# A change to a kernel

A Trainium2 kernel in raw Bass. Each change is traced through the code before it is run; then its result is given, and at the end why.

## The inputs

From the reference program:

~~~python
D_MODEL = 1024
BATCH = 1
SEQ = 512
DEPTH = 2
CHUNK = 64
EPS = 1e-6
ROPE_THETA = 10000.0
MASK_VALUE = -1e30
A_HEADS = 8
A_KV_HEADS = 2
A_HEAD_DIM = 64
A_WIDTH = A_HEADS * A_HEAD_DIM
A_KV_WIDTH = A_KV_HEADS * A_HEAD_DIM
WINDOW = 128
WINDOW_CHUNKS = WINDOW // CHUNK
B_GROUPS = 8
B_GROUP_DIM = 64
B_WIDTH = B_GROUPS * B_GROUP_DIM
B_BLOCK = 128
C_HEADS = 4
C_KEY_DIM = 128
C_VAL_DIM = 128
C_WIDTH = C_HEADS * C_KEY_DIM
N_BRANCH = 3
BRANCH_WIDTH = 512
IN_SIZES = (A_WIDTH, A_KV_WIDTH, A_KV_WIDTH, A_WIDTH,
            B_WIDTH, B_WIDTH, B_WIDTH,
            C_WIDTH, C_WIDTH, C_WIDTH, C_WIDTH,
            N_BRANCH * D_MODEL)
IN_WIDTH = sum(IN_SIZES)
SPLIT_IDX = tuple(int(i) for i in np.cumsum(IN_SIZES)[:-1])
kernel_name = "hybrid_swa_gmlp_hgrn2_block"
_drawn_inputs = setup_inputs
def setup_inputs(seed: int = 0) -> dict:
    key = jax.random.key(seed)
    ks = jax.random.split(key, 16)
    f32 = jnp.float32
    x = jax.random.normal(ks[0], (BATCH, SEQ, D_MODEL), f32)
    offsets = jax.random.randint(ks[1], (BATCH, 1), 0, 1024, dtype=jnp.int32)
    positions = (offsets + jnp.arange(SEQ, dtype=jnp.int32)[None, :]).astype(jnp.int32)
    w_in = jax.random.normal(ks[2], (DEPTH, D_MODEL, IN_WIDTH), f32) * D_MODEL ** -0.5
    b_merge = jax.random.normal(ks[3], (DEPTH, N_BRANCH, D_MODEL), f32) * 0.1
    w_branch = jax.random.normal(ks[4], (DEPTH, N_BRANCH, BRANCH_WIDTH, D_MODEL), f32) * BRANCH_WIDTH ** -0.5
    w_out = jax.random.normal(ks[5], (DEPTH, D_MODEL, D_MODEL), f32) * (0.5 * D_MODEL ** -0.5)
    norm_g = 1.0 + 0.05 * jax.random.normal(ks[6], (DEPTH, D_MODEL), f32)
    final_g = 1.0 + 0.05 * jax.random.normal(ks[7], (D_MODEL,), f32)
    attn_sinks = 0.5 * jax.random.normal(ks[8], (DEPTH, A_HEADS), f32)
    sp_w = jax.random.normal(ks[9], (DEPTH, B_GROUPS, B_BLOCK, B_BLOCK), f32) * (0.5 * B_BLOCK ** -0.5)
    sp_b = 1.0 + 0.1 * jax.random.normal(ks[10], (DEPTH, B_GROUPS, B_BLOCK), f32)
    sp_ln_g = 1.0 + 0.05 * jax.random.normal(ks[11], (DEPTH, B_WIDTH), f32)
    sp_ln_b = 0.05 * jax.random.normal(ks[12], (DEPTH, B_WIDTH), f32)
    hgrn_lb = jax.random.normal(ks[13], (DEPTH, C_WIDTH), f32)
    hgrn_norm_g = 1.0 + 0.05 * jax.random.normal(ks[14], (DEPTH, C_WIDTH), f32)
    return {"x": x, "positions": positions, "w_in": w_in, "b_merge": b_merge,
            "w_branch": w_branch, "w_out": w_out, "norm_g": norm_g, "final_g": final_g,
            "attn_sinks": attn_sinks, "sp_w": sp_w, "sp_b": sp_b, "sp_ln_g": sp_ln_g,
            "sp_ln_b": sp_ln_b, "hgrn_lb": hgrn_lb, "hgrn_norm_g": hgrn_norm_g}
def setup_inputs(seed=0):
    import zlib
    import numpy as np
    out = dict(_drawn_inputs(seed))
    spreads = {}
    factors = {'b_merge': 5.188,
     'attn_sinks': 62.35,
     'sp_b': 3.819,
     'sp_ln_g': 21.896,
     'sp_ln_b': 22.33,
     'hgrn_norm_g': 5.009}
    for name, (base, spread) in spreads.items():
        noise = np.random.default_rng([zlib.crc32(name.encode()), seed]).standard_normal(out[name].shape)
        drawn = base * np.exp(spread * noise) if base else spread * noise
        out[name] = __import__('jax').numpy.asarray(drawn.astype(out[name].dtype))
    for name, factor in factors.items():
        out[name] = (out[name] * factor).astype(out[name].dtype)
    return out
~~~

## The kernel

This version passes the check below. Parts that the changes do not touch are left out, as marked.

~~~python
from contextlib import ExitStack
import numpy as np
import concourse.bass as bass
from concourse import mybir
DEPTH, T, D = 2, 512, 1024
P = 128
KT = D // P
TB = T // P
A_HEADS, HD = 8, 64
EPS = 1e-6
ROPE_THETA = 10000.0
MASK_VALUE = -1e30
# ... lines 13 to 16 left out
UNITS = ([("kv", 0), ("q", 0), ("q", 1)]
# ... lines 18 to 20 left out
         + [(k, i - (k == "mix")) for i in range(13) for k in ("merge", "mix") if 0 <= i - (k == "mix") < 12]
         + [("out", o) for o in range(4)])
NU = len(UNITS)
# ... lines 24 to 26 left out
FIRST = {UNITS[u]: n for n, (u, t) in enumerate(JOBS) if t == 0}
# ... lines 28 to 37 left out
BY_VECTOR = ("cf", "cq", "ag", "bu", "bg", "cg", "merge", "mix", "out")
# ... lines 39 to 56 left out
LAST_OUT = 2 * NU - 4
# ... lines 58 to 78 left out
def build(nc, x, positions, w_in, b_merge, w_branch, w_out, norm_g, final_g, attn_sinks, sp_w, sp_b,
# ... lines 80 to 87 left out
    with ctx:
# ... lines 89 to 100 left out
        WLO = at("w_lo", [P, RB, KT * UC], r_raw, f32r)
# ... lines 102 to 156 left out
        assert DEPTH == 2
# ... lines 158 to 183 left out
        OUTH = at("out_high", [P, TB, T], r_raw)
        FGB = at("final_g_rows", [P, D], r_cos)
        SQD = at("squares", [P, T], r_sg)
        ID = CST[:, 0:P]
        FREQ, SIGN2 = (CST[:, P + MASKS + c:P + MASKS + c + 1] for c in (0, 1))
        def mask(lev):
            return CST[:, P + 4 * lev:P + 4 * (lev + 1)].bitcast(mybir.dt.uint8)
        MASK4 = CST[:, P:P + 8].bitcast(mybir.dt.uint8)
        def vectors(layer):
            return (VL[:, layer, 8:32], *(VL[:, layer, c:c + 4] for c in (32, 36, 40, 44)))
        SQL, SQH, SQB, RO = (small[:, c:c + 4] for c in (96, 100, 104, 108))
        PJ = [ctx.enter_context(nc.psum_tensor(f"pj{b}", [P, T], f32)) for b in range(NJP)]
        M = [ctx.enter_context(nc.psum_tensor(f"mx{b}", [P, T], f32)) for b in range(5)]
        def sem(name):
            return ctx.enter_context(nc.semaphore(name))
        PER_LAYER = dict(
            side_in=16 * 5, pj_done=NJ, act_evac=sum(e == "a" for e, _ in EVAC_NO),
            vec_evac=sum(e == "v" for e, _ in EVAC_NO), norm_sum=1, rstd_ready=1, vT_done=1, va_ready=1, clamped=2,
            vb_ready=1, sg_ready=len(SG_JOBS), gm_ready=24, rope_done=5, k_swapped=1, scores_done=4, negmax_ready=4,
            exp_done=4, probs_ready=4, pT_done=4, pT_evac=4, pv_done=4, oa_evac=4, first_zero=1, sig_ready=2,
            logf_ready=2, c_keys=2, diff_done=2 * LEVELS + 4, decay_ready=2 * LEVELS + 4, ops_ready=2 * LEVELS + 2,
            lev_done=2 * LEVELS + 2, at_evac=2 * LEVELS + 2, khat_ready=2, khT_done=2, khT_evac=2, upd_done=2,
            state_ready=2, oc_done=2, oc_root=2, oc_scaled=2, ocT_done=2, oc_ready=2, wT_in=16, wT_ready=1,
            ln_stats=1, ln_rstd=1, ln_scaled=1, gv_ready=1, sv_done=4, gated=len(SG_JOBS), br_hi=len(GATE_JOBS),
            br_lo=len(GATE_JOBS), y_full=KT, y_hi=KT, y_lo=KT, pool_step=1)
        per_layer = {}
        def lsem(name):
            s = sem(name)
            per_layer[s.num] = PER_LAYER[name]
            return s
        def counted(layer):
            return lambda s, v: layer * per_layer[s.num] + v
        raw_in = [sem(f"raw_in{b}") for b in range(RB)]
        rawx_in = [sem(f"rawx_in{o}") for o in range(2)]
        w_hi, w_lo, w_lo_vec = sem("w_hi"), sem("w_lo"), sem("w_lo_vec")
        vec_step, act_step = sem("vec_step"), sem("act_step")
        side_in = lsem("side_in")
        pj_done = lsem("pj_done")
        act_evac, vec_evac = lsem("act_evac"), lsem("vec_evac")
        norm_sum, rstd_ready = lsem("norm_sum"), lsem("rstd_ready")
        vT_done, va_ready = lsem("vT_done"), lsem("va_ready")
        clamped, vb_ready, sg_ready, gm_ready = (
            lsem(n) for n in ("clamped", "vb_ready", "sg_ready", "gm_ready"))
        pool_step = lsem("pool_step")
        rope_done, k_swapped = lsem("rope_done"), lsem("k_swapped")
        scores_done, negmax_ready, exp_done = lsem("scores_done"), lsem("negmax_ready"), lsem("exp_done")
        probs_ready, pT_done, pT_evac, pv_done = lsem("probs_ready"), lsem("pT_done"), lsem("pT_evac"), lsem("pv_done")
        oa_evac, first_zero = lsem("oa_evac"), lsem("first_zero")
        sig_ready, logf_ready = lsem("sig_ready"), lsem("logf_ready")
        c_keys = lsem("c_keys")
        diff_done, decay_ready, ops_ready = lsem("diff_done"), lsem("decay_ready"), lsem("ops_ready")
        lev_done, at_evac = lsem("lev_done"), lsem("at_evac")
        khat_ready, khT_done, khT_evac = lsem("khat_ready"), lsem("khT_done"), lsem("khT_evac")
        upd_done, state_ready, oc_done = lsem("upd_done"), lsem("state_ready"), lsem("oc_done")
        oc_root, oc_scaled, ocT_done, oc_ready = (lsem(n) for n in ("oc_root", "oc_scaled", "ocT_done", "oc_ready"))
        wT_in, wT_ready = lsem("wT_in"), lsem("wT_ready")
        ln_stats, ln_rstd, ln_scaled, gv_ready = lsem("ln_stats"), lsem("ln_rstd"), lsem("ln_scaled"), lsem("gv_ready")
        sv_done = lsem("sv_done")
        gated, br_hi, br_lo = lsem("gated"), lsem("br_hi"), lsem("br_lo")
        y_full, y_hi, y_lo = lsem("y_full"), lsem("y_hi"), lsem("y_lo")
        sq_ready, ss_added = sem("sq_ready"), sem("ss_added")
        xg_hi, xg_lo = sem("xg_hi"), sem("xg_lo")
        ss_ready = sem("ss_ready")
        x_in = [sem(f"x_in{j}") for j in range(KT // 2)]
        norm_in, vec_in, cst_in, pos_in = sem("norm_in"), sem("vec_in"), sem("cst_in"), sem("pos_in")
        first_in = [sem(f"first_in{q}") for q in range(2)]
        quarter_hi, quarter_lo = sem("quarter_hi"), sem("quarter_lo")
        fill_done, xT_done, xT_evac = sem("fill_done"), sem("xT_done"), sem("xT_evac")
        pro_step = sem("pro_step")
        p_half, p_turns = sem("p_half"), sem("p_turns")
        normT_done, p_norm, p_vec = sem("normT_done"), sem("p_norm"), sem("p_vec")
        p_bounds = sem("p_bounds")
        p_ms, p_root, p_rstd, p_diag = sem("p_ms"), sem("p_root"), sem("p_rstd"), sem("p_diag")
        vecT_done, p_diff, p_exp, p_trig, p_sin = sem("vecT_done"), sem("p_diff"), sem("p_exp"), sem("p_trig"), sem("p_sin")
        fg_in = sem("fg_in")
        o_done, o_sq, o_base, o_gain, o_rstd = (sem(n) for n in ("o_done", "o_sq", "o_base", "o_gain", "o_rstd"))
        xk_done, xk_evac, o_sum, o_root = sem("xk_done"), sem("xk_evac"), sem("o_sum"), sem("o_root")
        o_low, o_high, out_sent = sem("o_low"), sem("o_high"), sem("out_sent")
        magic = 1.5 * 2.0 ** 23
        two_pi = 2.0 * np.pi
        c1 = 6.28125
        c2 = float(np.float32(np.round((two_pi - c1) * 2.0 ** 21) / 2.0 ** 21))
        c3 = float(np.float32(two_pi - c1 - c2))
        def level_ops(p, lev):
            return HK[p] if lev == LEVELS - 1 else XL[lev % 2]
        def level_bank(lev):
            return (M[3][:, 0:T // 2], M[3][:, T // 2:T], M[4][:, 0:T // 2], M[4][:, T // 2:T], M[3][:, 0:T // 2])[lev]
        def out_bank(j):
            return (M[0:4] + PJ + M[4:])[j]
        def bank_of(n):
            return M[n] if n < 2 else PJ[n % NJP]
        def evacuated(eng, n, layer):
            which, value = EVAC_NO[n]
            s = act_evac if which == "a" else vec_evac
            eng.wait_ge(s, counted(layer)(s, value))
        def slot(v):
            return None if v in (LAST_OUT, LAST_OUT + 1) else (v - 2 * (v > LAST_OUT)) % RB
        def loads(v):
            return 16 * sum(slot(w) == slot(v) for w in range(v + 1))
        def jobs_to(v):
            return v // NU * NJ + JOBS_TO[v % NU]
        def hi_turn(v):
            layer, u = divmod(v, NU)
            return layer * (NU - len(ASIDE)) + u - sum(a < u for a in ASIDE)
        def hi_of(v):
            if v % NU in ASIDE:
                return WHX[ASIDE.index(v % NU)][:, :]
            return WHI[:, hi_turn(v) % WB, :]
        def hi_user(v):
            return max(w for w in range(v) if w % NU not in ASIDE and hi_turn(w) == hi_turn(v) - WB)
        def raw_of(v):
            return RAW[:, slot(v), :] if slot(v) is not None else RAWX[v - LAST_OUT][:, :]
        def unit_load(v):
            layer, u = divmod(v, NU)
            kind, i = UNITS[u]
            def w(col, n):
                return w_in[layer, :, col:col + n].rearrange("(k p) c -> p k c", p=P)
            buf = raw_of(v).rearrange("p (k c) -> p k c", c=UC)
            if kind == "mix":
                p, n = divmod(i, 3)
                rows = w_branch[layer, n, :, p * UC:(p + 1) * UC]
                return (buf[:, 0:4, :], rows.rearrange("(k p) c -> p k c", p=P))
            if kind == "out":
                return (buf, w_out[layer, :, i * UC:(i + 1) * UC].rearrange("(k p) c -> p k c", p=P))
            if kind == "kv":
                return (buf, w(AK, 2 * P))
            if kind == "merge":
                p, n = divmod(i, 3)
                return (buf, w(MG + n * D + p * UC, UC))
            if kind in ("ci", "bv"):
                c0 = CI if kind == "ci" else BV
                rows = w_in[layer, i * T:(i + 1) * T, c0:c0 + T]
# ... lines 316 to 318 left out
        def rows_of(v, half):
            kn = 4 if UNITS[v % NU][0] == "mix" else KT
# ... lines 321 to 324 left out
        def hi_part(v, half):
            k, c = rows_of(v, half)
            if v >= LAST_OUT:
                o = v - LAST_OUT
                return WOH[o // 2][:, k, o % 2 * UC:o % 2 * UC + UC]
            return hi_of(v).rearrange("p (k c) -> p k c", c=UC)[:, k, c]
        def lo_part(v, half):
            k, c = rows_of(v, half)
            if v >= LAST_OUT:
                o = v - LAST_OUT
                return WOL[o // 2][:, k, o % 2 * UC:o % 2 * UC + UC]
            return WLO[:, slot(v), :].rearrange("p (k c) -> p k c", c=UC)[:, k, c]
        def load_weights(eng, v):
            if slot(v) is None:
                eng.dma_start(*unit_load(v)).then_inc(rawx_in[v - LAST_OUT], 16)
            else:
                eng.dma_start(*unit_load(v)).then_inc(raw_in[slot(v)], 16)
        def weights_in(eng, v):
            if slot(v) is None:
                eng.wait_ge(rawx_in[v - LAST_OUT], 16)
# ... lines 345 to 353 left out
        def _(sp):
# ... lines 355 to 377 left out
            for v in range(RB, DEPTH * NU):
                if v == LAST_OUT:
                    sp.wait_ge(state_ready, counted(1)(state_ready, 2))
                elif v == LAST_OUT + 1:
                    sp.wait_ge(pj_done, NJ + JOBS_TO[UNITS.index(("mix", 9))])
# ... lines 383 to 393 left out
                if v == LAST_OUT - NU // 2:
# ... lines 395 to 404 left out
        def _(pe):
# ... lines 406 to 432 left out
            def program(layer):
                upto = counted(layer)
                def operands(n):
# ... lines 436 to 439 left out
                    if kind == "mix":
# ... lines 441 to 444 left out
                def claim(n, layer):
# ... lines 446 to 448 left out
                    elif t == 0:
                        pe.wait_ge(w_lo, layer * NU + u + 1)
                        pe.wait_ge(w_lo_vec, layer * NU + u + 1)
# ... lines 452 to 457 left out
                def project_both(n, layer):
                    claim(n, layer)
                    claim(n + 1, layer)
                    for k in range(KT):
                        if n == 0 and layer == 0:
# ... lines 463 to 467 left out
                            if k == KT // 4:
                                pe.wait_ge(w_lo, 1)
                            if k == KT // 2:
                                pe.wait_ge(w_lo_vec, 1)
# ... lines 472 to 482 left out
                def project(n, layer):
# ... lines 484 to 487 left out
                    if kind in ("ci", "bv"):
                        first = layer * NU + u - i
                        tok = slice((2 * i + t) * P, (2 * i + t + 1) * P)
                        for k in range(KT):
                            v = first + k // 4
                            if n == FIRST[(kind, 0)] and k == 4:
                                pe.wait_ge(w_lo, v + 1)
                                pe.wait_ge(w_lo_vec, v + 1)
# ... lines 496 to 500 left out
                    if kind == "mix" and i < 3 and t == 0:
# ... lines 502 to 614 left out
                            b = slice(tb * P, (tb + 1) * P)
                            last = pe.matmul(M[3 + hh][:, b], AT[:, hh, b], VC[:, tb, h * P:(h + 1) * P],
                                             start=True, stop=(tb == 0))
                            if tb > 0:
                                last = pe.matmul(M[3 + hh][:, b], QC[p][:, hh, b], ST[:, hh, tb - 1, :],
                                                 start=False, stop=True)
                    last.then_inc(oc_done, 1)
                def transpose_heads(p):
                    pe.wait_ge(oc_scaled, upto(oc_scaled, p + 1))
                    for hh in range(2):
                        for tb in range(TB):
                            b = slice(tb * P, (tb + 1) * P)
                            last = pe.transpose(M[3 + hh][:, b], AT[:, hh, b], ID)
                    last.then_inc(ocT_done, 1)
                def spatial(ct):
                    if ct == 0:
                        pe.wait_ge(wT_ready, upto(wT_ready, 1))
                        pe.wait_ge(gv_ready, upto(gv_ready, 1))
                        pe.wait_ge(oa_evac, upto(oa_evac, 4))
                    if ct == 3:
                        pe.wait_ge(gated, upto(gated, SG_JOBS.index(FIRST[("bu", 0)]) + 1))
                    bank = M[ct % 3]
                    for nb in range(TB):
                        for g in range(2):
                            c = (2 * ct + g) * HD
                            last = pe.matmul(bank[g * HD:(g + 1) * HD, nb * P:(nb + 1) * P], GV[:, nb, c:c + HD],
                                             WT[:, 2 * ct + g, :], start=True, stop=True)
                    last.then_inc(sv_done, 1)
                def x_to_tokens(j):
                    half, tb = divmod(j, TB)
                    if j == 0:
                        pe.wait_ge(gated, upto(gated, SG_JOBS.index(FIRST[("bu", 1)] + 1) + 1))
                    if j >= 2:
                        pe.wait_ge(xk_evac, j - 1)
                    for c in range(4):
                        last = pe.transpose(M[j % 2][:, c * P:(c + 1) * P],
                                            XT[:, 4 * half + c, tb * P:(tb + 1) * P], ID)
                    last.then_inc(xk_done, 1)
                hooks = {n: [] for n in range(NJ)}
                if layer == DEPTH - 1:
                    for j in range(2 * TB):
                        hooks[X_BACK + 3 * j].append((x_to_tokens, j))
                hooks[V_JOB + 2].append((transpose_values,))
                for j in range(4):
                    hooks[ATTN + 2 + 3 * j].append((transpose_probs, j))
                    hooks[ATTN + 3 + 3 * j].append((attend, j))
                for j in range(4):
                    hooks[ATTN + 3 * j].append((scores, j))
                for p, at_ in enumerate(STEPS):
                    hooks[at_["first"]].append((diagonal, p))
                    for lev in (0, 1):
                        hooks[at_["first"]].append((level, p, lev))
                    for lev in (2, 3):
                        hooks[at_["second"]].append((level, p, lev))
                    hooks[at_["last"]].append((level, p, LEVELS - 1))
                    for step, f in ((0, transpose_khat), (1, state_updates), (2, recurrent_out)):
                        hooks[at_["khat"] + step].append((f, p))
                    hooks[at_["heads"]].append((transpose_heads, p))
                for ct in range(4):
                    hooks[(25, 27, 27, 29)[ct]].append((spatial, ct))
                def out_tokens():
                    for j in range(2 * TB):
                        half, tb = divmod(j, TB)
                        rows = slice(tb * P, (tb + 1) * P)
                        if j == 4:
                            evacuated(pe, FIRST[("mix", 11)] + 1, layer)
                        if j % TB == 0:
                            pe.wait_ge(w_lo, LAST_OUT + 2 * half + 2)
                            pe.wait_ge(w_lo_vec, LAST_OUT + 2 * half + 2)
                        def add_y(j, k):
                            rows = slice(j % TB * P, (j % TB + 1) * P)
                            last = three(out_bank(j)[:, :], YH[:, k, rows], YL[:, k, rows], WOH[j // TB][:, k, :],
                                         WOL[j // TB][:, k, :], k == 0, k == KT - 1)
                            if k == KT - 1:
                                last.then_inc(o_done, 1)
                        if j == 0:
                            for k in range(KT):
                                pe.wait_ge(y_lo, upto(y_lo, k + 1))
                                add_y(0, k)
                                add_y(1, k)
                        elif j > 1:
                            for k in range(KT):
                                add_y(j, k)
                for n in range(NJ):
                    if n == FIRST[("out", 0)] and layer == DEPTH - 1:
                        out_tokens()
                        break
                    if n in (0, FIRST[("out", 0)]):
                        project_both(n, layer)
                    elif n not in (1, FIRST[("out", 0)] + 1):
                        project(n, layer)
                    if n == 1 and layer == 0:
                        pe.wait_ge(xT_evac, 5)
                    if n == 2 and layer == 0:
                        pe.wait_ge(xT_evac, KT)
                        pe.wait_ge(fill_done, 1)
                        pe.wait_ge(p_diag, 1)
                        for tb in range(TB):
                            last = pe.matmul(M[4][:, tb * P:(tb + 1) * P], ONE[:, :], DG[:, tb, :],
                                             start=True, stop=True)
                        last.then_inc(norm_sum, 1)
                    if n == 0 and layer > 0:
                        pe.wait_ge(ss_ready, layer)
                        pe.matmul(M[4][:, :], ONE[:, :], SS[:, :], start=True, stop=True)
                        for tb in range(TB):
                            last = pe.matmul(M[3][:, tb:tb + 1], SS[:, tb * P:(tb + 1) * P], ONE[:, 0:1],
                                             start=True, stop=True)
                        last.then_inc(norm_sum, 1)
                    for f, *a in hooks[n]:
                        f(*a)
            for layer in range(DEPTH):
                program(layer)
        @block.scalar
        def _(act):
            steps = [0]
            def chained(ins):
                steps[0] += 1
                ins.then_inc(act_step, 1)
                act.wait_ge(act_step, steps[0])
            act.dma_start(VN[:, :], norm_g.rearrange("l (k p) -> (l k) p", p=P)).then_inc(norm_in, 16)
            act.dma_start(VR[0:48, :], b_merge.rearrange("l n (k p) -> (l n k) p", p=P)).then_inc(vec_in, 16)
            act.dma_start(VR[48:56, :], hgrn_norm_g.rearrange("l (k p) -> (l k) p", p=P)).then_inc(vec_in, 16)
            act.dma_start(VR[56:64, :], hgrn_lb.rearrange("l (k p) -> (l k) p", p=P)).then_inc(vec_in, 16)
            def scaled_hi(k, layer):
                return act.activation(HH[:, k, :], XT[:, k, :], ACT.Copy, scale=VL[:, layer, k:k + 1])
            def split_half(v, half):
                act.activation(hi_part(v, half), raw_part(v, half), ACT.Copy).then_inc(w_hi, 1)
            def split_hi(v):
                weights_in(act, v)
                if v > LAST_OUT + 1:
                    act.wait_ge(pj_done, jobs_to(LAST_OUT - 1))
                elif v >= LAST_OUT:
                    act.wait_ge(pj_done, jobs_to(LAST_OUT - 3))
                elif v % NU == ASIDE[1]:
# ... lines 749 to 751 left out
                for half in range(2):
                    split_half(v, half)
# ... lines 754 to 777 left out
            split_half(0, 1)
# ... lines 779 to 792 left out
            def program(layer):
                upto = counted(layer)
                bm, hng, lb, oml, noml = vectors(layer)
                def evac(n):
# ... lines 797 to 800 left out
                    done = act_evac
# ... lines 802 to 804 left out
                    if kind in ("q", "k"):
# ... lines 806 to 812 left out
                        act.activation(QR[:, r % 3, :], src, ACT.Copy).then_inc(done, 1)
                    elif kind == "v":
                        act.activation(VF[:, :], src, ACT.Copy).then_inc(done, 1)
                    else:
# ... lines 817 to 820 left out
                        act.activation(dst[:, tb, :], src, fn, scale=RT[:, tb:tb + 1]).then_inc(done, 1)
# ... lines 822 to 916 left out
                def next_x(m):
# ... lines 918 to 921 left out
                    scaled_hi(m, DEPTH - 1).then_inc(xg_hi, 1)
# ... lines 923 to 964 left out
                if layer == DEPTH - 1:
# ... lines 966 to 998 left out
                for m in range(KT):
                    phase[FIRST[("mix", 3 * (m // 2) + 2)] + 1 + m % 2].append((y_high, m))
                    if layer < DEPTH - 1:
                        phase[FIRST[("out", 0)] + m + 1].append((next_x, m))
                for n in range(NJ + 4):
                    if layer == DEPTH - 1 and n >= FIRST[("out", 0)]:
# ... lines 1005 to 1007 left out
                        if j in (0, 2):
                            split_hi(LAST_OUT + 2 + j // 2)
# ... lines 1010 to 1012 left out
                    if n in PREP and 1 < layer * NU + PREP[n] < LAST_OUT:
                        split_hi(layer * NU + PREP[n])
                    if layer == DEPTH - 1 and n in (FIRST[("mix", 10)], FIRST[("mix", 11)]):
                        split_hi(LAST_OUT + (n > FIRST[("mix", 10)]))
                    for f, *a in phase[n]:
                        f(*a)
                    if n < NJ:
                        evac(n)
            for layer in range(DEPTH):
                program(layer)
        @block.gpsimd
        def _(pool):
            pool.memset(ONE[:, :], 1.0)
            pool.memset(EP, EPS)
            pool.memset(PIH, float(np.pi / 2)).then_inc(fill_done, 1)
            def sub(dst, full, hi):
                return pool.tensor_tensor(out=dst, in0=full, in1=hi.bitcast(f32), op=ALU.subtract)
            def split_lo(v):
                pool.wait_ge(w_hi, 2 * v + 1)
                sub(lo_part(v, 0), raw_part(v, 0), hi_part(v, 0)).then_inc(w_lo, 1)
            split_lo(1)
            pool.wait_ge(pos_in, 16)
            pool.tensor_copy(ANG[:, :], POSI[:, :]).then_inc(p_turns, 1)
            pool.wait_ge(p_turns, 1)
            pool.wait_ge(cst_in, 16)
            pool.tensor_scalar(ANG[:, :], ANG[:, :], FREQ, None, ALU.mult).then_inc(p_turns, 1)
            pool.wait_ge(p_turns, 2)
            pool.tensor_scalar(TRN[:, :], ANG[:, :], float(1.0 / two_pi), magic, ALU.mult, ALU.add).then_inc(p_turns, 1)
            pool.wait_ge(p_turns, 3)
            pool.tensor_scalar(TRN[:, :], TRN[:, :], -magic, None, ALU.add).then_inc(p_turns, 1)
            def program(layer):
                upto = counted(layer)
                def ln_affine():
                    pool.wait_ge(side_in, upto(side_in, 16 * 5))
                    pool.wait_ge(ln_scaled, upto(ln_scaled, 1))
                    pool.tensor_tensor(out=GV[:, :, :], in0=GV[:, :, :], op=ALU.mult,
                                       in1=LNG[:, :].unsqueeze(1).to_broadcast([P, TB, T])).then_inc(pool_step, 1)
                    pool.wait_ge(pool_step, upto(pool_step, 1))
                    pool.tensor_tensor(out=GV[:, :, :], in0=GV[:, :, :], op=ALU.add,
                                       in1=LNB[:, :].unsqueeze(1).to_broadcast([P, TB, T])).then_inc(gv_ready, 1)
                def branch_lo(n):
                    gi = GATE_JOBS.index(n)
                    pool.wait_ge(br_hi, upto(br_hi, gi + 1))
                    kind = KIND[n]
                    ct = n - FIRST[(kind, 0)]
                    if kind == "bg" and ct == 0:
                        pool.wait_ge(oc_done, upto(oc_done, 1))
                    if kind == "bg" and ct == 2:
                        pool.wait_ge(lev_done, upto(lev_done, 2 * (LEVELS + 1)))
                    if kind == "cg" and ct == 0:
                        pool.wait_ge(oc_done, upto(oc_done, 2))
                    sub(BRL[:, BRANCH[kind], ct, :], TT[:, gi % 2, :], BRH[:, BRANCH[kind], ct, :]).then_inc(br_lo, 1)
                def y_low(m):
                    pool.wait_ge(y_hi, upto(y_hi, m + 1))
                    sub(YL[:, m, :], TT[:, m % 2, :], YH[:, m, :]).then_inc(y_lo, 1)
                phase = {n: [] for n in range(NJ + 4)}
                phase[FIRST[("cq", 0)]].append((split_lo, layer * NU + ASIDE[0]))
                phase[23].append((ln_affine,))
                for n in GATE_JOBS:
                    late = KIND[n] == "cg" and n >= FIRST[("cg", 1)]
                    phase[STEPS[1]["heads"] + 1 if late else n + 2].append((branch_lo, n))
                for m in range(KT):
                    phase[FIRST[("mix", 3 * (m // 2) + 2)] + 1 + m % 2].append((y_low, m))
                for n in range(NJ + 4):
# ... lines 1077 to 1084 stand in the diff
                        split_lo(LAST_OUT + 2 + (n - NJ + 8) // 2)
            for layer in range(DEPTH):
                program(layer)
        @block.vector
        def _(dve):
            steps = [0]
            def chained(ins):
                steps[0] += 1
                ins.then_inc(vec_step, 1)
                dve.wait_ge(vec_step, steps[0])
            psteps = [0]
            def pchain(ins):
                psteps[0] += 1
                ins.then_inc(pro_step, 1)
                dve.wait_ge(pro_step, psteps[0])
            def angle_rest():
                dve.wait_ge(p_turns, 4)
                for c in (c1, c2, c3):
                    pchain(dve.scalar_tensor_tensor(out=ANG[:, :], in0=TRN[:, :], scalar=-c, in1=ANG[:, :],
                                                    op0=ALU.mult, op1=ALU.add))
                pchain(dve.tensor_scalar(ANG[:, :], ANG[:, :], 0.5, None, ALU.mult))
                dve.scalar_tensor_tensor(out=TRN[:, :], in0=ANG[:, :], scalar=-1.0, in1=ANG[:, :],
                                         op0=ALU.mult, op1=ALU.max).then_inc(p_half, 1)
            def first_low(k):
                dve.wait_ge(xg_hi, k + 1)
                dve.scalar_tensor_tensor(out=HL[:, k, :], in0=x_bank(k)[:, :], scalar=VL[:, 0, k:k + 1],
                                         in1=HH[:, k, :].bitcast(f32), op0=ALU.mult, op1=ALU.subtract)\
                   .then_inc(xg_lo, 1)
            def scaled_lo(k, layer, value):
                dve.wait_ge(xg_hi, value)
                return dve.scalar_tensor_tensor(out=HL[:, k, :], in0=XT[:, k, :], scalar=VL[:, layer, k:k + 1],
                                                in1=HH[:, k, :].bitcast(f32), op0=ALU.mult, op1=ALU.subtract)
            def split_half(v, half):
                dve.wait_ge(w_hi, 2 * v + 1 + half)
                dve.tensor_tensor(out=lo_part(v, half), in0=raw_part(v, half), in1=hi_part(v, half).bitcast(f32),
                                  op=ALU.subtract).then_inc(w_lo_vec if half else w_lo, 1)
            def split_lo(v):
                split_half(v, 1)
            def quarter(q):
                dve.wait_ge(w_hi if q else quarter_hi, 1)
                k = slice(2 * q, 2 * q + 2)
                raw, hi, lo = (a.rearrange("p (k c) -> p k c", c=UC)[:, k, :]
                               for a in (raw_of(0), WHI[:, 0, :], WLO[:, 0, :]))
                dve.tensor_tensor(out=lo, in0=raw, in1=hi.bitcast(f32), op=ALU.subtract)\
                   .then_inc(w_lo if q else quarter_lo, 1)
            def x_stats(j):
                dve.wait_ge(x_in[j], 16)
                for tb in range(TB):
                    last = dve.bn_stats(XS[:, tb, j, :], XTOK[:, tb, 2 * j * P:2 * (j + 1) * P])
                return last
            dve.wait_ge(normT_done, 1)
            dve.tensor_copy(VL[:, :, 0:8], M[1][:, 0:16].rearrange("p (l c) -> p l c", l=2)).then_inc(p_norm, 1)
            dve.wait_ge(p_norm, 1)
            dve.wait_ge(cst_in, 16)
            dve.wait_ge(vecT_done, 1)
            for c, cn, r0 in ((8, 24, 0), (32, 4, 48)):
                dve.tensor_copy(VL[:, :, c:c + cn], PJ[2][:, r0:r0 + 2 * cn].rearrange("p (l c) -> p l c", l=2))
            dve.tensor_copy(LBT[:, 24:32], PJ[2][:, 56:64]).then_inc(p_vec, 1)
            first_low(0)
            quarter(0)
            first_low(1)
            x_stats(0)
            first_low(2)
            quarter(1)
            first_low(3)
            x_stats(1)
            split_half(0, 1)
            first_low(4)
            first_low(5)
            x_stats(2)
            first_low(6)
            first_low(7)
            split_lo(1)
            pchain(x_stats(3))
            for tb in range(TB):
                last = dve.bn_aggr(MV[:, tb, :], XS[:, tb, :, :])
            pchain(last)
            pchain(dve.tensor_tensor(out=MS, in0=MV[:, :, 0], in1=MV[:, :, 0], op=ALU.mult))
            dve.tensor_tensor(out=MS, in0=MS, in1=MV[:, :, 1], op=ALU.add).then_inc(p_ms, 1)
            dve.wait_ge(p_vec, 1)
            L0, L1, mx = LBT[:, 24:28], LBT[:, 28:32], LBT[:, 0:4]
            pchain(dve.tensor_tensor(out=mx, in0=L0, in1=L1, op=ALU.max))
            dve.tensor_tensor(out=LBT[:, 4:8], in0=L0, in1=mx, op=ALU.subtract)
            dve.tensor_tensor(out=LBT[:, 8:12], in0=L1, in1=mx, op=ALU.subtract).then_inc(p_diff, 1)
            def trig():
                dve.wait_ge(p_sin, 1)
                pchain(dve.tensor_tensor(out=SIN[:, :], in0=SH[:, :], in1=CH[:, :], op=ALU.mult))
                pchain(dve.tensor_scalar(SIN[:, :], SIN[:, :], SIGN2, None, ALU.mult))
                pchain(dve.tensor_tensor(out=COS[:, :], in0=SH[:, :], in1=SH[:, :], op=ALU.mult))
                dve.tensor_scalar(COS[:, :], COS[:, :], -2.0, 1.0, ALU.mult, ALU.add).then_inc(p_trig, 1)
                dve.wait_ge(p_trig, 1)
            def rstd_diagonal():
                dve.wait_ge(p_root, 1)
                dve.reciprocal(RT, MS).then_inc(p_rstd, 1)
                dve.wait_ge(p_rstd, 1)
                dve.tensor_tensor(out=DG[:, :, :], in0=ID.unsqueeze(1).to_broadcast([P, TB, P]),
                                  in1=RT.unsqueeze(2).to_broadcast([P, TB, P]), op=ALU.mult).then_inc(p_diag, 1)
            def bounds():
                dve.wait_ge(p_exp, 1)
                e0, e1, sm, p0, p1 = (LBT[:, c:c + 4] for c in (12, 16, 32, 36, 40))
                pchain(dve.tensor_tensor(out=sm, in0=e0, in1=e1, op=ALU.add))
                pchain(dve.reciprocal(sm, sm))
# ... lines 1187 to 1189 left out
                pchain(dve.tensor_tensor(out=VL[:, 0, 36:40], in0=p0, in1=p0, op=ALU.subtract))
                pchain(dve.tensor_tensor(out=VL[:, 1, 36:40], in0=p1, in1=p0, op=ALU.subtract))
# ... lines 1192 to 1195 left out
            def program(layer):
                upto = counted(layer)
                bm, hng, lb, oml, noml = vectors(layer)
                def evac(n):
# ... lines 1200 to 1215 left out
                    elif kind == "merge":
                        if i >= 2:
                            evacuated(dve, FIRST[("mix", i - 2)] + t, layer)
                        dve.tensor_tensor(out=GM[:, i % 2, t, :], in0=src, in1=RS[:, :], op=ALU.mult)\
                           .then_inc(vec_evac, 1)
                    elif kind == "mix":
# ... lines 1222 to 1304 left out
                def block4_diffs(p):
# ... lines 1306 to 1312 left out
                    dve.scalar_tensor_tensor(out=E[0][:, :].rearrange("p (b u) -> p b u", u=4), in0=b, scalar=2.0,
                                             in1=mid2.unsqueeze(2).to_broadcast([P, 2 * T // 4, 4]),
                                             op0=ALU.mult, op1=ALU.subtract).then_inc(diff_done, 1)
# ... lines 1316 to 1324 left out
                def diffs(p, lev):
# ... lines 1326 to 1330 left out
                    dve.tensor_tensor(out=e[:, :, 0, :], in0=mid, in1=b[:, :, 0, :], op=ALU.subtract)
                    dve.tensor_tensor(out=e[:, :, 1, :], in0=b[:, :, 1, :], in1=mid, op=ALU.subtract).then_inc(diff_done, 1)
# ... lines 1333 to 1388 left out
                def block_diffs(p):
                    b = BC[p][:, :, :].rearrange("p h (c t) -> p h c t", t=P)
                    dve.wait_ge(ops_ready, upto(ops_ready, (LEVELS + 1) * (p + 1) - 1))
                    for hh in range(2):
                        last = dve.tensor_tensor(out=E[1][:, hh * 3 * P:(hh + 1) * 3 * P].rearrange("p (c t) -> p c t", t=P),
                                                 in0=b[:, hh, 0:3, P - 1:P].to_broadcast([P, 3, P]),
                                                 in1=b[:, hh, 0:3, :], op=ALU.subtract)
# ... lines 1396 to 1446 left out
                def layer_norm_scale():
                    dve.wait_ge(ln_rstd, upto(ln_rstd, 1))
                    for tb in range(TB):
                        last = dve.tensor_scalar(GV[:, tb, :], GV[:, tb, :], MV[:, tb, 0:1], RL[:, tb:tb + 1],
                                                 ALU.subtract, ALU.mult)
# ... lines 1452 to 1478 left out
                def next_x(m):
# ... lines 1480 to 1487 left out
                    scaled_lo(m, DEPTH - 1, (layer + 1) * KT + m + 1).then_inc(xg_lo, 1)
# ... lines 1489 to 1534 left out
                        for lev in (2, 3):
                            phase[at_["first_ops"]].append((diffs, p, lev))
                    phase[at_["first_taken"]].append((take_block4, p))
                    for lev in (0, 1):
                        phase[at_["first_taken"]].append((take_level, p, lev))
                    for lev in (2, 3):
                        phase[at_["second_ops"]].append((operands, p, lev))
                    phase[at_["second_ops"]].append((diffs, p, 4))
                    for lev in (2, 3):
                        phase[at_["second_taken"]].append((take_level, p, lev))
                    phase[at_["second_taken"]].append((block_diffs, p))
                    phase[at_["last_taken"]].append((take_level, p, LEVELS - 1))
                    phase[at_["decayed"]].append((decayed, p))
                    phase[at_["khat"] + 2].append((states, p))
                    phase[at_["scaled"]].append((head_scaled, p))
                    phase[at_["heads"] + 1].append((heads_taken, p))
                phase[STEPS[0]["keys"]].append((split_lo, layer * NU + ASIDE[0]))
                for p in range(2):
                    recurrence(p)
                if layer == 0:
                    phase[ATTN + 1].append((bounds,))
                for j in range(4):
                    phase[ATTN + 1 + 3 * j].append((normalise, j))
                for p in range(2):
                    recurrence_rest(p)
                phase[STEPS[0]["first_taken"]].append((split_lo, layer * NU + UNITS.index(("cq", 1))))
                for j in range(4):
                    phase[ATTN + 4 + 3 * j].append((attn_out, j))
                phase[22].append((spatial_mask,))
                phase[22].append((layer_norm_stats,))
                phase[22].append((layer_norm_scale,))
                for n in SG_JOBS:
                    late = KIND[n] == "cg" and n >= FIRST[("cg", 1)]
                    phase[STEPS[1]["heads"] + 1 if late else n + 2].append((gate_product, n))
                for lev in (2, 3):
                    phase[STEPS[1]["first_ops"]].append((diffs, 1, lev))
                if layer < DEPTH - 1:
                    for m in range(KT):
                        phase[FIRST[("out", 0)] + m + 1].append((next_x, m))
                dve.memset(VB[64:128, 0, :], 0.0).then_inc(first_zero, 1)
                for n in range(NJ + 4):
                    if layer == DEPTH - 1 and n >= FIRST[("out", 0)]:
                        j = n - FIRST[("out", 0)]
                        for f, *a in phase[n]:
                            f(*a)
                        if j in (0, 2):
                            split_lo(LAST_OUT + 2 + j // 2)
                        if 1 <= j <= 2 * TB:
                            out_scaled(j - 1)
                        continue
                    v = layer * NU + (PREP[n] if n in PREP and UNITS[PREP[n] % NU] != ("cq", 1) else -NU)
                    early = n <= FIRST[("cf", 0)] or n < NJ and JOBS[n][0] >= UNITS.index(("merge", 0)) - 1
                    early = early and n != STEPS[1]["khat"] + 2
                    if 1 < v < LAST_OUT and early:
                        split_lo(v)
                    due = 1 < v < LAST_OUT and not early
                    for f, *a in phase[n]:
                        if due and (f in (normalise, bounds, gate_product)
                                    or f is diffs and n == STEPS[1]["block_ops"]
                                    or f is operands and n == STEPS[1]["second_ops"]):
                            split_lo(v)
                            due = False
                        f(*a)
# ... lines 1598 to 1604 stand in the diff
                program(layer)
_INS = ["x", "positions", "w_in", "b_merge", "w_branch", "w_out", "norm_g", "final_g", "attn_sinks", "sp_w",
        "sp_b", "sp_ln_g", "sp_ln_b", "hgrn_lb", "hgrn_norm_g"]
def kernel(**inputs):
    import numpy as _np
    import concourse.bacc as _bacc
    from concourse import mybir as _mybir
    from concourse.bass_utils import run_bass_kernel_spmd as _run
    nc = _bacc.Bacc("TRN2", target_bir_lowering=False, num_devices=1)
    arrays = {f"in_{n}": _np.ascontiguousarray(inputs[n]) for n in _INS}
    arrays["in_consts"] = constants()
    arrays["in_sp_w"] = _np.ascontiguousarray(_np.transpose(arrays["in_sp_w"], (0, 3, 1, 2)))
    args = {n[3:]: nc.dram_tensor(n, a.shape, _mybir.dt.from_np(a.dtype), kind="ExternalInput").ap()
            for n, a in arrays.items()}
    o = nc.dram_tensor("out_0", (1, T, D), _mybir.dt.float32, kind="ExternalOutput").ap()
    build(nc, out=o, **args)
    return _run(nc, [arrays], core_ids=[0]).results[0]["out_0"]
~~~

## The check

Each version is built for the chip and then run in the instruction-level simulator with its race detector on. The run must end, and the outputs must be finite and agree with the reference within bounds. A version can fail by a data race, a semaphore race, a deadlock, NaN or inf, wrong values, a read of memory that it has not written, or a refusal by the build. The simulator fills memory that was never written with NaN and refuses most reads of bytes that still belong to an earlier tile.

## Change 1, to the kernel above

~~~diff
--- before.py
+++ after.py
@@ -1077,8 +1077,6 @@
                     v = layer * NU + PREP.get(n, -NU)
                     if 1 < v < LAST_OUT:
                         split_lo(v)
-                    if layer == DEPTH - 1 and n in (FIRST[("mix", 10)], FIRST[("mix", 11)]):
-                        split_lo(LAST_OUT + (n > FIRST[("mix", 10)]))
                     for f, *a in phase[n]:
                         f(*a)
                     if layer == DEPTH - 1 and n in (NJ - 8, NJ - 6):
@@ -1598,7 +1596,8 @@
                     if due:
                         split_lo(v)
                     if layer == DEPTH - 1 and n in (FIRST[("mix", 10)] + 1, FIRST[("mix", 11)]):
-                        split_lo(LAST_OUT + (n > FIRST[("mix", 10)] + 1))
+                        split_half(LAST_OUT + (n > FIRST[("mix", 10)] + 1), 0)
+                        split_half(LAST_OUT + (n > FIRST[("mix", 10)] + 1), 1)
                     if n < NJ:
                         evac(n)
             for layer in range(DEPTH):
~~~

### Trace

1. The diff.
   - Pool hunk: drops `split_lo(LAST_OUT)` and `split_lo(LAST_OUT + 1)` at jobs `mix 10` and `mix 11` of layer 1. Each held a wait `w_hi >= 2*v + 1`, a subtract into `lo_part(v, 0)` (buffer `WOL[0]`) and one increment of `w_lo`.
   - Vector hunk: at `mix 10` + 1 and `mix 11`, `split_lo` (half 1) becomes `split_half(.., 0)` then `split_half(.., 1)`, touching `RAWX`, `WOH[0]`, `WOL[0]`, `w_hi`, `w_lo` and `w_lo_vec`.

2. Totals. `.then_inc(w_lo_vec if half else w_lo, 1)` gives one `w_lo` for half 0 and one `w_lo_vec` for half 1, per unit. Pool formerly gave the two `w_lo` increments. With L = LAST_OUT, `out_tokens` waits for L + 2 and then L + 4 on each semaphore. The sums are unchanged, so no wait starves on the count.

3. Operands and data. Does half 0 have its inputs? `dve.wait_ge(w_hi, 2 * v + 1 + half)` gives 2L + 1 for half 0 and 2L + 2 for half 1. ScalarE increments after each half, so `WOH` half 0 is written, and `weights_in` on ScalarE precedes it. The operation is the same subtract with `.bitcast(f32)` that Vector already runs for half 1. All operands are in SBUF, so it is legal.

4. Deadlock. Vector's half 0 comes at `mix 10` + 1, before that job's evacuation. ScalarE's `split_hi(L)` waits for `jobs_to(L - 3)`, and L - 3 is `merge 11`, because the list ends merge 11, mix 10, mix 11, out. For L + 1 at `mix 11` the wait is the same. Vector already needed `w_hi >= 2*v + 2` in that place, which is stronger. No new cycle follows.

5. Overwrite. Was `WOL[0]` half 0 free at this time? Pool had no wait of its own beyond `w_hi`, so the freeing rests on ScalarE's `pj_done` wait. Vector inherits the same wait. The allocation of `WOL` is left out.

6. Meaning of `w_lo`. PE's claim uses `pe.wait_ge(w_lo, layer * NU + u + 1)`. For `mix 11`, unit L - 1, that is `w_lo >= L`. This is meant to say that Pool's halves through L - 1 have landed. Pool still makes the increment for L - 1 through `PREP`, since `1 < v < LAST_OUT`; Vector now makes the one for L. Can Vector's arrive first?

7. With Pool delayed after unit L - 2, `w_lo` stands at L - 1. Vector needs `w_hi >= 2L + 1`, supplied by ScalarE after `merge 11` on PE. That PE work needed only `w_lo >= L - 2`. Vector's evacuation of `mix 10` needs `w_lo >= L - 1`, still without Pool's L - 1 half. So Vector's increment can bring the count to L and release PE into `WLO` rows Pool has not written. PE's `w_lo_vec >= L` covers only half 1.

8. Does another edge tie Vector to Pool? A `TT` reuse could wait on `y_lo`. `y_low(5)` stands at `mix 8` + 2, which is the first `merge 10` job. Such an edge would cover Pool's splits up to there, but not later ones. `PREP` and Vector's `mix` evacuation are left out, so the exact job of Pool's L - 1 split is not shown. The separate L split stood at `mix 10`, four jobs ahead of use; a like lead puts L - 1 at `merge 11`, past the covered point. The overview page of the Trainium skill says engines are independent streams synchronised only through semaphores, so issue position alone orders nothing between Pool and Vector.

9. Other end: can Pool's L + 2 replace Vector's L + 1? At NJ - 8 Pool runs `y_low(7)` before that split, waiting on `y_hi` 8. That follows the `mix 11` result, and Vector issues the L + 1 halves before evacuating `mix 11`. ScalarE's wait for `jobs_to(L - 1)` also stands before L + 2. The printed chain closes this side if Vector produces `y_full`; that line is left out.

10. Weighing. Counts, operands and waits for data hold. The weak place is one counter now fed by Pool for L - 1 and Vector for L, with no printed edge between the two increments while PE waits for L. The early code also mixes the engines on `w_lo` (`quarter(1)` and Pool's unit 1), which leaves some doubt. The forecast is a semaphore race at PE's wait for `mix 11`.

Verdict before the run: it fails with a semaphore race (chance of passing: 36 in 100).

### Result

The version failed with a semaphore race.

~~~text
SemaphoreRace: DVE (I-9322) increments semaphore 106:w_lo from 90 to 91 and is not ordered after PE (I-5894)'s wait for it >= 90, which can be met by Pool (I-7578) (incremented it to 90) and also by this update: on hardware the wait may pass after either.
~~~

## Trying a fix

Steps 6 and 7 found this fault. The message puts LAST_OUT at 90: PE (I-5894) waits in `mix 11` for `w_lo` >= 90, Pool (I-7578) makes unit 89's increment, and DVE (I-9322) makes unit 90's. Vector must wait for Pool's increment before adding its own.

~~~diff
--- before.py
+++ after.py
@@ -1597,4 +1597,5 @@
                         split_lo(v)
                     if layer == DEPTH - 1 and n in (FIRST[("mix", 10)] + 1, FIRST[("mix", 11)]):
+                        dve.wait_ge(w_lo, LAST_OUT)
                         split_half(LAST_OUT + (n > FIRST[("mix", 10)] + 1), 0)
                         split_half(LAST_OUT + (n > FIRST[("mix", 10)] + 1), 1)
~~~

The new wait orders Vector's 91 after the increments that PE's wait for 90 counts, and totals stay unchanged. Pool's 93 follows `y_low(7)`, likely behind Vector's 92 through `y_full`. The risk is deadlock: Pool's unit 89 split must not need a later Vector evacuation. Vector's existing `w_hi` wait already implies ScalarE split that unit, and `y_low(6)` comes only after `mix 11` starts. The placement in `PREP` and a hidden buffer race remain smaller doubts. Chance of passing: 85 in 100.

The patched version passed the check.

The pass bears out the cause and shows that `dve.wait_ge(w_lo, LAST_OUT)` closes the race without deadlock in the simulator; the patched version was not run on a chip. It cures the fault and keeps both halves on Vector, but Vector may no longer run ahead of Pool there. "Vector must wait" is too strong: a separate semaphore could serve. The wait's second pass is redundant. That `y_full` comes from Vector stays a guess.

## Why change 1 failed

The rule comes from the message and the detector's ordering: an increment that a `>=` wait did not count is safe if ordered after the wait, or after the increments that the wait counted. Before the change Pool's program order supplied the second.

A chip could be harmed (not run): if Pool is late, PE could read `WLO` half 0 before Pool's subtract lands, since the Trainium skill's architecture page says engines synchronise only through semaphores.

The trace in hindsight. The forecast was right. Steps 6 and 7 hold and decided it. Steps 7 and 8 rested on left-out lines, `JOBS_TO`, `PREP` and Vector's `mix` evacuation, and step 8's "a like lead" is a guess. Step 8 asked for an edge from Pool to Vector; the patched version adds that edge and passes, which agrees with its having been absent. Step 5's allocation of `WOL` and step 9's producer of `y_full` stay unprinted, but the pass shows no fault in either.

To carry over. When work that increments a counting semaphore moves to another engine while the old engine still increments it, check for each wait whether the new engine's later increment can stand in for the old engine's outstanding one; an unchanged total does not show that it cannot.
